# A change to a kernel

A Trainium2 kernel in raw Bass. Each change is traced through the code before it is run; then its result is given, and at the end why.

## The inputs

From the reference program:

~~~python
D_MODEL = 1024
BATCH = 1
SEQ = 256
DEPTH = 2
N_MIXERS = 2
HEAD_DIM = 64
N_HEADS = D_MODEL // HEAD_DIM
N_RWKV = (DEPTH + 1) // 2
N_MOBA = DEPTH // 2
DECAY_LORA = max(32, int(round(1.8 * D_MODEL ** 0.5 / 32)) * 32)
AAA_LORA = max(32, int(round(1.8 * D_MODEL ** 0.5 / 32)) * 32)
GATE_LORA = max(32, int(round(0.6 * D_MODEL ** 0.8 / 32)) * 32)
GN_EPS = HEAD_DIM * 1e-5
MOBA_BLOCK = 256
MOBA_TOPK = 3
Q_CHUNK = 128
ROPE_THETA = 10000.0
D_FF = -(-8 * D_MODEL // (3 * 256)) * 256
ALPHA = (2 * DEPTH) ** 0.25
BETA = (8 * DEPTH) ** -0.25
LN_EPS = 1e-5
DEPTH_2 = 4
N_MIXERS_2 = 3
N_A_LAYERS = (DEPTH_2 + 2) // 3
N_B_LAYERS = (DEPTH_2 + 1) // 3
N_C_LAYERS = DEPTH_2 // 3
RMS_EPS = 1e-6
CONV_W = 3
NA_HEAD_DIM = 64
NA_HEADS = D_MODEL // NA_HEAD_DIM
GRID_W = 64
NA_MAX_ROWS = 8
NA_COLS = 16
NA_QCOLS = 16
NA_SPAN = NA_QCOLS + NA_COLS
HYENA_ORDER = 2
HYENA_BANDS = 16
HYENA_EMB = 1 + 2 * HYENA_BANDS
HYENA_FILTER_HIDDEN = 64
HYENA_DECAY_TARGET = 1e-2
def setup_inputs(seed=0):
    out = dict(first_inputs(seed))
    for name, value in second_inputs(seed + 1).items():
        if name != "x":
            out[name + "_2"] = value
    return out
def setup_inputs(seed=0):
    import zlib
    import numpy as np
    out = dict(_drawn_inputs(seed))
    spreads = {}
    factors = {'rwkv_w1': 3.936,
     'rwkv_w2': 3.85,
     'rwkv_a0': 2.766,
     'rwkv_k_k': 3.86,
     'rwkv_gn_b': 5.739,
     'b_q_norm_g_2': 8.0,
     'b_k_norm_g_2': 8.0,
     'b_rpb_2': 36.557,
     'c_short_b_2': 6.875,
     'c_f_b1_2': 8.0,
     'c_f_b2_2': 8.0,
     'c_f_freq_2': 8.0}
    for name, (base, spread) in spreads.items():
        noise = np.random.default_rng([zlib.crc32(name.encode()), seed]).standard_normal(out[name].shape)
        drawn = base * np.exp(spread * noise) if base else spread * noise
        out[name] = __import__('jax').numpy.asarray(drawn.astype(out[name].dtype))
    for name, factor in factors.items():
        out[name] = (out[name] * factor).astype(out[name].dtype)
    return out
~~~

## The kernel

This version passes the check below. Parts that the changes do not touch are left out, as marked.

~~~python
from contextlib import ExitStack, contextmanager
import numpy as np
import concourse.bass as bass
from concourse import mybir
F32 = mybir.dt.float32
F32R = mybir.dt.float32r
BF16 = mybir.dt.bfloat16
U32 = mybir.dt.uint32
ALU = mybir.AluOpType
ACT = mybir.ActivationFunctionType
AX_X = mybir.AxisListType.X
P = 128
SEQ, D = 256, 1024
TT, KT = SEQ // P, D // P
HEADS, HD = 16, 64
PAIRS = HEADS // 2
FF = 2816
FK = FF // P
FB = FF // 256
SLOTS = 4
# ... lines 21 to 39 left out
IN_Q, OUT_Q, FFN_Q = 3 * D // 512 * 4, KT, FB * 4 + FK
LAYERS = ("rwkv", "ffn", "moba", "ffn", "conv", "ffn", "near", "ffn", "hyena", "ffn", "conv", "ffn")
# ... lines 42 to 44 left out
        self.engine, self.count, self.inside = engine, {}, None
# ... lines 46 to 54 left out
        before = dict(self.count)
# ... lines 56 to 63 left out
def program(nc, A, out, layers=LAYERS):
    ctx = ExitStack()
    quarters = sum(FFN_Q if kind == "ffn" else IN_Q + OUT_Q for kind in layers)
    def keep(name, shape, dtype=F32):
        return ctx.enter_context(nc.sbuf_tensor(name, shape, dtype))
    def sem(name):
        return ctx.enter_context(nc.semaphore(name))
    def scope(*tensors):
        with ExitStack() as s:
            return [s.enter_context(nc.sbuf_tensor(n, shape, (dtype or [F32])[0])) for n, shape, *dtype in tensors]
# ... lines 74 to 76 left out
    wlo = keep("w_lo", [P, SLOTS, QW], F32R)
    ah, al = scope(("operand_hi", [P, KT, SEQ], F32R), ("operand_lo", [P, KT, SEQ], F32R))
# ... lines 79 to 82 left out
    taps = keep("taps_sb", [P, 2, 3, KT])
# ... lines 84 to 89 left out
    acc = ctx.enter_context(nc.psum_tensor("acc", [P, 4, 512], F32))
    aux = ctx.enter_context(nc.psum_tensor("aux", [P, 4, 512], F32))
    with ExitStack() as s:
        def rwkv(name, shape, dtype=F32):
            return s.enter_context(nc.sbuf_tensor(name, shape, dtype))
# ... lines 95 to 104 left out
        DCOL = rwkv("decay_col", [P, KT])
# ... lines 106 to 109 left out
        VEC, L1, L2, LW, LA, MU = scope(
            ("vec_rw", [P, 3, D]), ("l1_rw", [P, KT, 2 * LORA + GLORA]), ("l2_rw", [LORA + 1, 2, D]),
            ("lora_w", [LORA + 1, SEQ]), ("lora_a", [LORA + 1, SEQ]), ("mu_sb", [P, 6, KT]))
# ... lines 113 to 125 left out
    with ExitStack() as s:
        def attend(name, shape, dtype=F32):
            return s.enter_context(nc.sbuf_tensor(name, shape, dtype))
        QTOK, KTOK, VTOK = attend("q_at", [P, TT, D]), attend("k_at", [P, TT, D]), attend("v_at", [P, TT, D])
        QT, KTT2 = attend("q_turned", [P, KT, SEQ]), attend("k_turned_at", [P, KT, SEQ])
        PR, PT = attend("probs_at", [P, 2, TT, 2, SEQ]), attend("probs_turned", [P, 2, TT, SEQ])
        ROT = attend("rot_at", [P, TT, 512])
        SUMS, NMAX, RSUM = attend("sums_at", [P, TT, HEADS]), attend("nmax_at", [P, TT, HEADS]), attend("rsum_at", [P, TT, HEADS])
# ... lines 134 to 138 left out
    OH, OL, CT, ZT, CV, YT = scope(
        ("conv_hi", [P, KT, SEQ], F32R), ("conv_lo", [P, KT, SEQ], F32R), ("c_conv", [P, KT, SEQ]),
        ("z_conv", [P, KT, SEQ]), ("conv_out", [P, KT, SEQ]), ("y_conv", [P, KT, SEQ]))
    HV, HX1, HX2, HF, FR, EO, WIN, SKIP, RN, DFT, IDFT, EMBT, FW, FW3, TAPS3, FCOL, H1, ARG, ONES = scope(
# ... lines 143 to 145 left out
        ("f_w12", [FHID, 2, FHID]), ("f_w3_sb", [FHID, 2 * D]), ("taps3_sb", [P, 4, 3 * KT]), ("f_cols", [FHID, 3]),
# ... lines 147 to 151 left out
    w_lo = [sem(f"w_lo{s}") for s in range(SLOTS)]
    w_used = [sem(f"w_used{s}") for s in range(SLOTS)]
    m = {n: sem(n) for n in (
# ... lines 155 to 163 left out
        "in_done", "qk_square", "qk_summed", "qk_done", "qk_turned", "qk_copied", "scores_ready", "max_ready", "probs_ready", "probs_normed",
# ... lines 165 to 173 left out
    def nth(q, at=None):
        n = q // SLOTS + 1
        return n if at is None else at[0] * (at[1] // SLOTS) + n
    start = {}
    total = 0
    for n, kind in enumerate(layers):
        start[n] = total
        total += FFN_Q if kind == "ffn" else IN_Q + OUT_Q
    block = ctx.enter_context(nc.Block())
    @block.sync
    def _(sp):
        sp.dma_start(MU[:], A["mu"]).then_inc(m["x_in"], 16)
        sp.dma_start(XT[:, 0:4, :], A["xT"][:, 0:4, :]).then_inc(m["x_in"], 16)
        sp.dma_start(XT[:, 4:KT, :], A["xT"][:, 4:KT, :]).then_inc(m["x2_in"], 16)
# ... lines 188 to 191 left out
        with sp.Fori(0, rest) as i:
            for s in range(SLOTS):
                sp.wait_ge(w_lo[s], i + 1)
                sp.dma_start(raw[:, s, :], A["weights"][bass.ds(i * SLOTS + (SLOTS + s), 1)].rearrange("q p n -> (q p) n"))\
                  .then_inc(w_full[s], 16)
        for q in range((rest + 1) * SLOTS, quarters):
            sp.wait_ge(w_lo[q % SLOTS], nth(q) - 1)
# ... lines 199 to 204 left out
    def _(pe):
        due = Tally(pe)
        def part_tokens(q, i, pair, t):
            s = (q + i) % SLOTS
            for kk in range(2):
                kt = 2 * i + kk
                for x, w in PE_PASSES:
                    mm = pe.matmul(acc[:, 2 * pair + t, :], (ah, al)[x][:, kt, t * P:(t + 1) * P],
                                   W[w][:, s, kk * 512:(kk + 1) * 512],
                                   start=(kt == 0 and (x, w) == (0, 0)), stop=(kt == KT - 1 and (x, w) == (1, 0)))
            return mm
        def block_tokens(q, pair, at=None, operand_half=None):
            for i in range(4):
                if operand_half and i % 2 == 0:
                    operand_half()
                pe.wait_ge(w_lo[(q + i) % SLOTS], nth(q + i, at))
                for t in range(TT):
                    mm = part_tokens(q, i, pair, t)
                mm.then_inc(w_used[(q + i) % SLOTS], 1)
        def first_block(q, src, turn_after):
            turn(src, 0)
            for t in range(TT):
                for i in range(4):
                    if i % 2 == 0:
                        pe.wait_ge(m["operand_ready"], due(m["operand_ready"]))
                    if t == 0:
                        pe.wait_ge(w_lo[(q + i) % SLOTS], nth(q + i))
                    mm = part_tokens(q, i, 0, t)
                    if t == TT - 1:
                        mm.then_inc(w_used[(q + i) % SLOTS], 1)
                    elif i == turn_after:
                        turn(src, 1)
        def block_channels(q, pair, operand_waits=False, after={}):
            for i in range(4):
# ... lines 239 to 241 left out
                pe.wait_ge(w_lo[s], nth(q + i))
                for kk in range(2):
                    kt = 2 * i + kk
                    for c in range(4):
                        for x, w in PE_PASSES:
                            mm = pe.matmul(acc[:, 2 * pair + c // 2, (c % 2) * SEQ:(c % 2 + 1) * SEQ],
                                           W[w][:, s, kk * 512 + c * P:kk * 512 + (c + 1) * P], (ah, al)[x][:, kt, :],
                                           start=(kt == 0 and c % 2 == 0 and (x, w) == (0, 0)),
                                           stop=(kt == KT - 1 and c % 2 == 1 and (x, w) == (1, 0)), skip_group_check=True)
                mm.then_inc(w_used[s], 1)
                if i in after:
                    after[i]()
        def project(q, tiles, hi, lo, before, first=0):
            steps = [(kt, t) for t in (first, 1 - first) for kt in range(4)]
            steps += [(kt, t) for kt in range(4, tiles - 4) for t in range(TT)]
            steps += [(kt, t) for t in range(TT) for kt in range(tiles - 4, tiles)]
            seen = set()
            for kt, t in steps:
                s = (q + kt) % SLOTS
                if (kt, t) in before:
                    before[kt, t]()
                if kt not in seen:
                    pe.wait_ge(w_lo[s], nth(q + kt))
                for c in range(2):
                    for x, w in PE_PASSES:
                        mm = pe.matmul(acc[:, 2 * t + c, :], (hi, lo)[x][:, kt, t * P:(t + 1) * P],
                                       W[w][:, s, c * 512:(c + 1) * 512],
                                       start=(kt == 0 and (x, w) == (0, 0)), stop=(kt == tiles - 1 and (x, w) == (1, 0)))
                if kt in seen:
                    mm.then_inc(w_used[s], 1)
                elif kt == tiles - 1:
                    mm.then_inc(m["half_done"], 1)
                seen.add(kt)
# ... lines 275 to 277 left out
        def turn(src, t, ready=1):
            if ready:
                pe.wait_ge(m["token_ready"], due(m["token_ready"], ready))
            for kt in range(KT):
                mm = pe.transpose(aux[:, 2 * t + kt // 4, (kt % 4) * P:(kt % 4 + 1) * P], src[:, t, kt * P:(kt + 1) * P], ident[:])
                if kt % 4 == 3:
                    mm.then_inc(m["turned"], 1)
        def rwkv(q):
            def lora1(lo, hi, bank, src):
                for kt in range(KT):
                    mm = pe.matmul(aux[0:hi - lo, bank, 0:SEQ], L1[:, kt, lo:hi], src[:, kt, :],
                                   start=(kt == 0), stop=(kt == KT - 1))
# ... lines 290 to 319 left out
            for t in range(TT):
                for c in range(2):
                    mm = pe.matmul(acc[:, 2 * t + c, :], LA[:, t * P:(t + 1) * P], L2[:, 1, c * 512:(c + 1) * 512], start=True, stop=True)
            mm.then_inc(m["lora2_ready"], 1)
            for t, banks in enumerate((aux, acc)):
# ... lines 325 to 330 left out
            for k in range(KT):
# ... lines 332 to 336 left out
            bank = lambda c, b: (acc, aux)[c][:, b, :]
# ... lines 338 to 341 left out
            def turn_group(n, g):
                for k in range(2):
                    for t in range(TT):
                        mm = pe.transpose(acc[:, (0, 1, 3, 2)[n], k * SEQ + t * P:k * SEQ + (t + 1) * P],
# ... lines 346 to 451 left out
            for t in range(TT):
                for c in range(2):
                    cs = slice(c * 512, (c + 1) * 512)
                    pe.matmul(acc[:, 2 * t + c, :], SG[:, t * P:(t + 1) * P], G2[:, cs], start=True, stop=False)
                    mm = pe.matmul(acc[:, 2 * t + c, :], SGb[:, t * P:(t + 1) * P], G2b[:, cs], start=False, stop=True)
# ... lines 457 to 459 left out
            project(q + IN_Q, KT, ah, al, operand_steps())
# ... lines 461 to 476 left out
        def attention(q, near):
# ... lines 478 to 484 left out
            def scores(p):
                for t in range(TT):
                    keys = SEQ if near else (t + 1) * P
                    for h in range(2):
                        of = slice(h * HD, (h + 1) * HD)
                        mm = pe.matmul(aux[:, h, t * SEQ:t * SEQ + keys], QT[of, p, t * P:(t + 1) * P], KTT2[of, p, 0:keys],
                                       start=True, stop=False, skip_group_check=True)
                    for h in range(2):
                        if near:
                            cs = slice((TT - TT * t) * GRID_W, (TT - TT * t) * GRID_W + SEQ)
                            pe.matmul(aux[:, h, t * SEQ:(t + 1) * SEQ], IDR[:], BIASH[:, 2 * p + h, cs], start=False, stop=False,
                                      skip_group_check=True)
                            mm = pe.matmul(aux[:, h, t * SEQ:(t + 1) * SEQ], IDR[:], BIASL[:, 2 * p + h, cs], start=False, stop=True,
                                           skip_group_check=True)
                        else:
                            mm = pe.matmul(aux[:, h, t * SEQ + t * P:t * SEQ + (t + 1) * P], identb[:, 0:P], CAUSAL[:],
                                           start=False, stop=True, skip_group_check=True)
                mm.then_inc(m["scores_ready"], 1)
            def turn_probs(p):
                for t in range(TT):
                    pe.wait_ge(m["probs_normed"], due(m["probs_normed"]))
                for h in range(2):
                    for t in range(TT):
                        for k in range(TT if near else t + 1):
                            mm = pe.transpose(aux[:, 2 + h, k * SEQ + t * P:k * SEQ + (t + 1) * P], PR[:, p % 2, t, h, k * P:(k + 1) * P], ident[:])
                    mm.then_inc(m["probs_turned"], 1)
            def values(p):
                pe.wait_ge(m["probs_copied_a"], due(m["probs_copied_a"]))
                pe.wait_ge(m["probs_copied_v"], due(m["probs_copied_v"]))
                for k in range(TT):
                    seen_by = slice(0 if near else k * P, SEQ)
                    for h in range(2):
                        of = slice(h * HD, (h + 1) * HD)
                        mm = pe.matmul(aux[of, 2, seen_by], VTOK[:, k, (2 * p + h) * HD:(2 * p + h + 1) * HD], PT[:, h, k, seen_by],
                                       start=(k == 0), stop=(k == TT - 1), skip_group_check=True)
                mm.then_inc(m["o_ready"], 1)
            def project_part(kt, t):
                s = (q + IN_Q + kt) % SLOTS
                if t == 0:
                    pe.wait_ge(m["operand_ready"], due(m["operand_ready"]))
                    pe.wait_ge(w_lo[s], nth(q + IN_Q + kt))
                for c in range(2):
                    for x, w in PE_PASSES:
                        mm = pe.matmul(acc[:, 2 * t + c, :], (ah, al)[x][:, kt, t * P:(t + 1) * P], W[w][:, s, c * 512:(c + 1) * 512],
                                       start=(kt == 0 and (x, w) == (0, 0)), stop=(kt == KT - 1 and (x, w) == (1, 0)))
                if t == TT - 1:
                    mm.then_inc(w_used[s], 1)
                elif kt == KT - 1:
                    mm.then_inc(m["half_done"], 1)
            for j in range(6):
# ... lines 535 to 540 stand in the diff
                    first_block(q, tok if near else X, 1 if near else 3)
                if j == 3:
                    pe.wait_ge(m["qk_done"], due(m["qk_done"], 2))
                    turn_qk(QTOK)
                if j == 4:
                    pe.wait_ge(m["qk_done"], due(m["qk_done"], 2))
                    pe.wait_ge(m["qk_copied"], due(m["qk_copied"], 4))
                    turn_qk(KTOK)
            if near:
                due(m["in_done"], 4)
                pe.wait_ge(m["ident_r_set"], due(m["ident_r_set"]))
# ... lines 552 to 572 stand in the diff
            for j in range(6):
                if j >= 2:
                    freed = m["c_done"] if j < 4 else m["z_done"]
                    pe.wait_ge(freed, due(freed))
                block_channels(q + 4 * j, j % 2, operand_waits=(j == 0))
            ready = lambda: pe.wait_ge(m["conv_lo_done"], due(m["conv_lo_done"]))
            project(q + IN_Q, KT, OH, OL, {(0, 0): ready, (0, 1): ready})
        def hyena(q):
            def mlp(k):
                if k:
                    pe.wait_ge(m["mlp_done"], due(m["mlp_done"]))
                weights, x = (FW[:, 1, :], H1) if k else (FW[0:EMB, 0, :], EMBT)
                pe.matmul(aux[0:FHID, 0, 0:SEQ], weights, x[:], start=True, stop=True).then_inc(m["mlp_ready"], 1)
            def taps(r, pairs):
                t, d = r // 2, r % 2
                if r >= pairs:
                    pe.wait_ge(m["filt_done"], due(m["filt_done"]))
                for c in range(2):
                    mm = pe.matmul(aux[:, 2 * (r % pairs) + c, :], H1[:, t * P:(t + 1) * P], FW3[:, d * D + c * 512:d * D + (c + 1) * 512],
                                   start=True, stop=True)
                mm.then_inc(m["filt_ready"], 1)
            def freq(k, pairs):
# ... lines 595 to 622 left out
            def dft(r):
                f, c = r // 2, r % 2
                for part, mat in enumerate((f, 2 + f)):
                    for t in range(TT):
                        mm = pe.matmul(acc[:, 2 * (r % 2) + part, :], DFT[:, t, mat, :], HV[:, t, c * 512:(c + 1) * 512],
# ... lines 628 to 645 left out
            for n in range(ORDER):
# ... lines 647 to 657 left out
                for t in range(TT):
                    for c in range(2):
                        if (t, c) == (0, 1):
                            pe.wait_ge(m["dft_done"], due(m["dft_done"]))
                        for f in range(4):
                            mm = pe.matmul(acc[:, 2 * t + c, :], IDFT[:, f, t * P:(t + 1) * P], FR[:, f, c * 512:(c + 1) * 512],
# ... lines 664 to 678 left out
            project(q + IN_Q, KT, ah, al, operand_steps())
        for n, kind in enumerate(layers):
            {"rwkv": rwkv, "ffn": lambda q: ffn(q, n > LAYER_NORMS), "moba": lambda q: attention(q, False), "near": lambda q: attention(q, True),
             "conv": conv, "hyena": hyena}[kind](start[n])
    @block.scalar
    def _(act):
        due = Tally(act)
        def split(q, at=None):
            s = q % SLOTS
            act.wait_ge(w_full[s], 16 * nth(q) if at is None else at[0] * (16 * at[1] // SLOTS) + 16 * nth(q))
            if q >= SLOTS:
                act.wait_ge(w_used[s], nth(q - SLOTS, at))
            act.activation(whi[:, s, :], raw[:, s, :], ACT.Copy).then_inc(w_hi[s], 1)
        def ahead(q, n, at=None):
            for k in range(n):
                if q + k + SLOTS < quarters:
                    split(q + k + SLOTS, at)
# ... lines 696 to 703 left out
        def residual(n, q):
            more = n < len(layers) - 1
            rms = more and n >= LAYER_NORMS - 1
            def square(t):
# ... lines 708 to 711 left out
                act.activation(tok[:, t, :], X[:, t, :], ACT.Square, accum_out=stat[:, 56 + t:57 + t]).then_inc(m["square_ready"], 1)
# ... lines 713 to 731 left out
        def rwkv(q):
            def copy_out(dst, c, q):
                act.wait_ge(w_used[q % SLOTS], nth(q))
                for t in range(TT):
                    last = act.activation(dst[:, t, c * 512:(c + 1) * 512], acc[:, 2 * c + t, :], ACT.Copy)
# ... lines 737 to 741 left out
            def project_out(dst, q, mixes_between):
                for c in range(2):
                    ahead(q + 4 * c, 4)
                    if c and mixes_between is not None:
                        act.wait_ge(w_used[(q + 7) % SLOTS], nth(q + 7))
# ... lines 747 to 750 left out
            for h in range(2):
                split(q + h)
                mix_hi(0, h)
            split(q + 2)
            split(q + 3)
# ... lines 756 to 766 left out
            for dst, src in ((DEC, aux), (IC, acc)):
# ... lines 768 to 772 left out
            for t in range(TT):
                act.wait_ge(m["cum_ready"], due(m["cum_ready"]))
                for dst, b, sign in zip(DECAYS[t], (0, 0, 2), (1.0, -1.0, 1.0)):
                    if t == 0 and b:
                        act.wait_ge(m["k_done"], due(m["k_done"]))
                    act.activation(dst.rearrange("p (c n) -> p c n", c=2), (aux, acc)[t][:, b:b + 2, :], ACT.Exp, scale=sign)\
                       .then_inc(m["exp_ready"], 1)
            act.wait_ge(m["span_ready"], due(m["span_ready"]))
            act.activation(DCOL[:], aux[:, 0, 0:KT], ACT.Exp).then_inc(m["exp_ready"], 1)
            bank = lambda c, b: (acc, aux)[c][:, b, :]
            def turned_group(n):
                act.wait_ge(m["group_turned"], due(m["group_turned"]))
                act.activation(ART[:, :, :, 1 - n, :], acc[:, n, :].rearrange("p (k t n) -> p k t n", k=2, t=TT), ACT.Copy)\
# ... lines 786 to 816 left out
            ahead(q + IN_Q, OUT_Q - 4)
        def ffn(q, before_near):
            def silu(q, odd, pair, at=None):
                act.wait_ge(w_used[(q + 3) % SLOTS], nth(q + 3, at))
                for t in range(TT):
                    last = act.activation(SILU[:, odd, t, :], acc[:, 2 * pair + t, 0:256], ACT.Silu)
# ... lines 823 to 831 left out
                    silu(q + 4 + 4 * b, 1 - b, 1 - b, (i, 8))
                    hidden_hi(HH[:, bass.ds(i * 4 + 2 * b, 2), :], b)
            hidden_hi(HH[:, FK - 2:FK, :], 0)
            if not before_near:
                ahead(q + FB * 4, FK - 4)
                return
            for k in range(FK - 4):
                ahead(q + FB * 4 + k, 1)
                if k < PAIRS:
                    act.wait_ge(m["bias_masked"], due(m["bias_masked"]))
                    act.activation(BIASH[:, 2 * k:2 * k + 2, :], BIAS[:, 2 * k:2 * k + 2, :], ACT.Copy).then_inc(m["bias_hi_ready"], 1)
        def attention(q, near):
            grid = lambda x: x.rearrange("p (g n) -> p g n", n=GRID_W)
            def copy_turned(dst, backwards):
                for b in range(4):
                    act.wait_ge(m["qk_turned"], due(m["qk_turned"]))
                    for kk in range(2):
                        src = aux[:, b, kk * SEQ:(kk + 1) * SEQ]
                        if backwards:
                            last = act.activation(grid(dst[:, 2 * b + kk, :]), grid(src)[:, :, ::-1], ACT.Copy)
                    if not backwards:
                        last = act.activation(dst[:, 2 * b:2 * b + 2, :], aux[:, b, :], ACT.Copy)
# ... lines 854 to 860 stand in the diff
                    dst = (QTOK, KTOK)[j // 2]
                    act.activation(dst[:, :, (j % 2) * 512:(j % 2 + 1) * 512], acc[:, 2 * (j % 2):2 * (j % 2) + 2, :], ACT.Copy)
                    if j:
                        act.wait_ge(m["qk_summed"], due(m["qk_summed"]))
                    act.activation(ROT[:], acc[:, 2 * (j % 2):2 * (j % 2) + 2, :], ACT.Square).then_inc(m["qk_square"], 1)
                if j == 3:
                    copy_turned(QT, near)
                if j == 4:
                    copy_turned(KTT2, False)
            def exponentials(p):
                act.wait_ge(m["max_ready"], due(m["max_ready"]))
                for t in range(TT):
                    keys = SEQ if near else (t + 1) * P
                    for h in range(2):
                        n = 2 * p + h
                        last = act.activation(PR[:, p % 2, t, h, 0:keys], aux[:, h, t * SEQ:t * SEQ + keys], ACT.Exp, bias=NMAX[:, t, n:n + 1],
                                              accum_out=SUMS[:, t, n:n + 1])
                    last.then_inc(m["probs_ready"], 1)
            def copy_probs():
                act.wait_ge(m["probs_turned"], due(m["probs_turned"]))
                due(m["probs_turned"])
                if near:
                    act.activation(PT[:, 0], aux[:, 2, :].rearrange("p (k n) -> p k n", k=TT), ACT.Copy).then_inc(m["probs_copied_a"], 1)
                else:
                    act.activation(PT[:, 0, 0, :], aux[:, 2, 0:SEQ], ACT.Copy)
                    act.activation(PT[:, 0, 1, P:SEQ], aux[:, 2, SEQ + P:2 * SEQ], ACT.Copy).then_inc(m["probs_copied_a"], 1)
            def output_hi(p):
# ... lines 888 to 901 stand in the diff
                if j < 2:
                    act.wait_ge(w_used[(q + 4 * j + 3) % SLOTS], nth(q + 4 * j + 3))
                    act.activation(CT[:, 4 * j:4 * j + 4, :].rearrange("p (b k) n -> p b (k n)", b=2), acc[:, 2 * j:2 * j + 2, :], ACT.Copy)\
                       .then_inc(m["c_done"], 1)
                if j >= 4:
                    act.wait_ge(m["y_done"], due(m["y_done"]))
                    act.activation(OH[:, 4 * (j - 4):4 * (j - 3), :], YT[:, 4 * (j - 4):4 * (j - 3), :], ACT.Copy).then_inc(m["conv_hi_done"], 1)
            ahead(q + IN_Q, OUT_Q - 4)
        def hyena(q):
            def sine():
                act.wait_ge(m["arg_ready"], due(m["arg_ready"]))
                act.activation(H1[:], ARG[:, 0, :], ACT.Sin).then_inc(m["mlp_done"], 1)
            def absolute(filt, h):
                if h == 0:
                    act.wait_ge(m["tap0_joined"], due(m["tap0_joined"], 2))
                for x in TAPS[filt][2 * h:2 * h + 2]:
                    act.activation(x, x, ACT.Abs).then_inc(m["filt_abs"], 1)
            two = lambda x: x.rearrange("p (c n) -> p c n", c=2)
            def freq(k, pairs):
                act.wait_ge(m["freq_ready"], due(m["freq_ready"]))
                b = 2 * freq_pair(k, pairs)
# ... lines 923 to 953 left out
            ahead(q + IN_Q, OUT_Q - 4)
        for n, kind in enumerate(layers):
            {"rwkv": rwkv, "ffn": lambda q: ffn(q, "near" in layers[n + 1:n + 2]), "moba": lambda q: attention(q, False),
             "near": lambda q: attention(q, True), "conv": conv, "hyena": hyena}[kind](start[n])
            residual(n, start[n] + (FFN_Q if kind == "ffn" else IN_Q + OUT_Q))
    @block.vector
    def _(dve):
        due = Tally(dve)
        def split(q, at=None):
            s = q % SLOTS
            dve.wait_ge(w_hi[s], nth(q, at))
            dve.tensor_tensor(wlo[:, s, :], raw[:, s, :], whi[:, s, :].bitcast(F32), ALU.subtract).then_inc(w_lo[s], 1)
        def ahead(q, n, at=None):
            for k in range(n):
                if q + k + SLOTS < quarters:
                    split(q + k + SLOTS, at)
        def used(q, at=None):
            dve.wait_ge(w_used[q % SLOTS], nth(q, at))
# ... lines 972 to 987 left out
        def residual(n, q):
# ... lines 989 to 993 left out
            def add(t):
                if t == 0:
                    dve.wait_ge(m["half_done"], due(m["half_done"]))
                else:
                    used(q - 1)
                cols = X[:, t, :].rearrange("p (c n) -> p c n", c=2)
                if layer_norm:
                    last = dve.scalar_tensor_tensor(out=cols, in0=cols, scalar=ALPHA, in1=acc[:, 2 * t:2 * t + 2, :], op0=ALU.mult, op1=ALU.add)
                else:
                    last = dve.tensor_tensor(cols, cols, acc[:, 2 * t:2 * t + 2, :], ALU.add)
# ... lines 1004 to 1074 left out
        def rwkv(q):
# ... lines 1076 to 1100 left out
            split(q)
            half_lo(0, 0)
            mix(0, 0, 1)
            split(q + 1)
            half_lo(0, 1)
            dve.wait_ge(m["mix_ready"], due(m["mix_ready"], 2))
            split(q + 2)
            split(q + 3)
# ... lines 1109 to 1156 left out
            bank = lambda c, b: (acc, aux)[c][:, b, :]
# ... lines 1158 to 1183 left out
            def turned_group():
                for n, dst in enumerate((KTT, BTT)):
                    dve.wait_ge(m["group_turned"], due(m["group_turned"], 3 - 2 * n))
                    for e in range(2):
                        of = slice(e * HD, (e + 1) * HD)
                        last = dve.tensor_copy(dst[of, e:GROUP:2, :], acc[of, 3 - n, :].rearrange("p (k n) -> p k n", k=2))
# ... lines 1190 to 1232 left out
            for t in range(TT):
                cols = tok[:, t, :].rearrange("p (c n) -> p c n", c=2)
                dve.tensor_tensor(cols, cols, acc[:, 2 * t:2 * t + 2, :], ALU.mult).then_inc(m["token_ready"], 1)
            both_operands()
            ahead(q + IN_Q, OUT_Q - 4)
        def ffn(q, before_near):
            def hidden(odd, pair):
                dve.wait_ge(m["silu_ready"], due(m["silu_ready"]))
                for t in range(TT):
                    dve.tensor_tensor(HM[:, odd, t, :], SILU[:, odd, t, :], acc[:, 2 * pair + t, 256:512], ALU.mult).then_inc(m["hidden_ready"], 1)
# ... lines 1243 to 1252 left out
                    hidden_lo(HL[:, ks, :], HH[:, ks, :], b, m["hidden_lo"])
            hidden_lo(HL[:, FK - 2:FK, :], HH[:, FK - 2:FK, :], 0, m["hidden_last"])
            if not before_near:
                ahead(q + FB * 4, FK - 4)
                return
            def masked(k):
                rows = BIAS[:, 2 * k:2 * k + 2, :].rearrange("p h (r n) -> p (h r) n", n=GRID_W)
                dve.tensor_tensor(rows, rows, wide(BMASK[:], [P, 2 * BIAS_ROWS, GRID_W], 1), ALU.add).then_inc(m["bias_masked"], 1)
            dve.wait_ge(m["bias_in"], due(m["bias_in"], 16 * (1 + 2 * BIAS_ROWS)))
            masked(0)
            for k in range(FK - 4):
                ahead(q + FB * 4 + k, 1)
                if k < PAIRS:
                    if k + 1 < PAIRS:
                        masked(k + 1)
                    dve.wait_ge(m["bias_hi_ready"], due(m["bias_hi_ready"]))
                    hs = slice(2 * k, 2 * k + 2)
                    dve.tensor_tensor(BIASL[:, hs, :], BIAS[:, hs, :], BIASH[:, hs, :].bitcast(F32), ALU.subtract).then_inc(m["bias_ready"], 1)
        def attention(q, near):
            if near:
                dve.wait_ge(m["near_in"], due(m["near_in"], 16 * 2))
# ... lines 1274 to 1280 stand in the diff
                dst, cs, banks = (QTOK, KTOK, VTOK)[j // 2], slice((j % 2) * 512, (j % 2 + 1) * 512), acc[:, 2 * (j % 2):2 * (j % 2) + 2, :]
                if j >= 4:
                    dve.tensor_copy(dst[:, :, cs], banks).then_inc(m["in_done"], 1)
                elif near:
                    own = dst[:, :, cs].rearrange("p t (h d) -> p t h d", d=HD)
                    dve.wait_ge(m["qk_square"], due(m["qk_square"]))
                    dve.tensor_reduce(stat[:, 0:16], ROT[:].rearrange("p t (h d) -> p (t h) d", d=HD), AX_X, ALU.add).then_inc(m["qk_summed"], 1)
                    dve.wait_ge(m["qk_summed"], due(m["qk_summed"]))
                    dve.tensor_scalar(stat[:, 0:16], stat[:, 0:16], 1.0 / HD, RMS_EPS, ALU.mult, ALU.add).then_inc(m["ms_ready"], 1)
                    ahead(q + 4 * j + 4, 1)
                    dve.wait_ge(m["rstd_ready"], due(m["rstd_ready"]))
                    for t in range(TT):
                        last = dve.tensor_tensor(own[:, t], own[:, t], wide(rstd[:, 8 * t:8 * t + 8], [P, 8, HD], 2), ALU.mult)
                    last.then_inc(m["in_done"], 1)
                    dve.wait_ge(m["in_done"], due(m["in_done"]))
                    for t in range(TT):
                        last = dve.tensor_tensor(own[:, t], own[:, t], wide(QG[:, 2 - j // 2, :], [P, 8, HD], 1), ALU.mult)
                    last.then_inc(m["qk_done"], 1)
                    dve.wait_ge(m["qk_done"], due(m["qk_done"]))
                else:
                    for t in range(TT):
# ... lines 1302 to 1308 left out
                    last.then_inc(m["in_done"], 1)
                    dve.wait_ge(m["in_done"], due(m["in_done"]))
# ... lines 1311 to 1313 left out
            due(m["in_done"], 2)
            grid = lambda x: x.rearrange("p (g n) -> p g n", n=GRID_W)
            def maxima(p):
                dve.wait_ge(m["scores_ready"], due(m["scores_ready"]))
                both = aux[:, 0:2, :].rearrange("p h (t k) -> p h t k", t=TT)
                if near:
                    last = dve.tensor_reduce(NMAX[:, :, 2 * p:2 * p + 2].rearrange("p t h -> p h t"), both, AX_X, ALU.max, negate=True)
                else:
                    for t in range(TT):
                        last = dve.tensor_reduce(NMAX[:, t, 2 * p:2 * p + 2], both[:, :, t, 0:(t + 1) * P], AX_X, ALU.max, negate=True)
                last.then_inc(m["max_ready"], 1)
            def normed(p):
                for t in range(TT):
                    keys = SEQ if near else (t + 1) * P
                    dve.wait_ge(m["probs_ready"], due(m["probs_ready"]))
                    step(dve.reciprocal(RSUM[:, t, 2 * p:2 * p + 2], SUMS[:, t, 2 * p:2 * p + 2]))
                    for h in range(2):
                        n = 2 * p + h
                        last = dve.tensor_scalar(PR[:, p % 2, t, h, 0:keys], PR[:, p % 2, t, h, 0:keys], RSUM[:, t, n:n + 1], None, ALU.mult)
                    last.then_inc(m["probs_normed"], 1)
            def copy_probs():
                dve.wait_ge(m["probs_turned"], due(m["probs_turned"], 2))
                if near:
                    last = dve.tensor_copy(PT[:, 1], aux[:, 3, :].rearrange("p (k n) -> p k n", k=TT))
                else:
                    dve.tensor_copy(PT[:, 1, 0, :], aux[:, 3, 0:SEQ])
                    last = dve.tensor_copy(PT[:, 1, 1, P:SEQ], aux[:, 3, SEQ + P:2 * SEQ])
                last.then_inc(m["probs_copied_v"], 1)
            def output_lo(p):
                dve.wait_ge(m["hi_ready"], due(m["hi_ready"]))
# ... lines 1344 to 1360 stand in the diff
                ahead(q + 4 * j, 4)
                banks = acc[:, 2 * (j % 2):2 * (j % 2) + 2, :]
                ks = range(4 * (j % 2), 4 * (j % 2) + 4)
                part = lambda x: x[:, ks[0]:ks[-1] + 1, :]
                pairs = lambda x: part(x).rearrange("p (b k) n -> p b (k n)", b=2)
                if j >= 2:
                    used(q + 4 * j + 3)
                if j in (2, 3):
                    dve.wait_ge(m["c_done"], due(m["c_done"]))
                    dve.tensor_tensor(pairs(ZT), pairs(CT), banks, ALU.mult).then_inc(m["z_done"], 1)
                    dve.wait_ge(m["z_done"], due(m["z_done"]))
                    for k in ks:
                        last = dve.tensor_scalar(CV[:, k, :], ZT[:, k, :], tap(1, k), None, ALU.mult)
                    step(last)
                    for k in ks:
                        last = dve.scalar_tensor_tensor(out=CV[:, k, 1:SEQ], in0=ZT[:, k, 0:SEQ - 1], scalar=tap(0, k), in1=CV[:, k, 1:SEQ],
                                                        op0=ALU.mult, op1=ALU.add)
                    step(last)
                    for k in ks:
                        last = dve.scalar_tensor_tensor(out=CV[:, k, 0:SEQ - 1], in0=ZT[:, k, 1:SEQ], scalar=tap(2, k), in1=CV[:, k, 0:SEQ - 1],
                                                        op0=ALU.mult, op1=ALU.add)
                    step(last)
# ... lines 1383 to 1386 left out
            ahead(q + IN_Q, OUT_Q - 4)
        def hyena(q):
# ... lines 1389 to 1409 left out
            def convolve(j):
                used(q + 4 * j + 3)
                if j >= 2:
                    dve.wait_ge(m["cv_turned"], due(m["cv_turned"]))
                src = lambda c: acc[:, 2 * (j % 2) + c // 2, (c % 2) * SEQ:(c % 2 + 1) * SEQ]
# ... lines 1415 to 1441 left out
            for n in range(ORDER):
                for r in range(4):
                    f, c = r // 2, r % 2
                    cs = slice(c * 512, (c + 1) * 512)
                    re, im = acc[:, 2 * (r % 2), :], acc[:, 2 * (r % 2) + 1, :]
# ... lines 1447 to 1464 left out
                for t in range(TT):
                    dve.wait_ge(m["idft_ready"], due(m["idft_ready"]))
                    step(dve.tensor_tensor(two(tok[:, t, :]), acc[:, 2 * t:2 * t + 2, :], two(RN[:]), ALU.mult))
# ... lines 1468 to 1478 left out
            ahead(q + IN_Q, OUT_Q - 4)
        convs = 0
        for n, kind in enumerate(layers):
# ... lines 1482 to 1484 left out
            else:
                {"rwkv": rwkv, "ffn": lambda q: ffn(q, "near" in layers[n + 1:n + 2]), "moba": lambda q: attention(q, False),
                 "near": lambda q: attention(q, True), "hyena": hyena}[kind](start[n])
            residual(n, start[n] + (FFN_Q if kind == "ffn" else IN_Q + OUT_Q))
    @block.gpsimd
    def _(pool):
        due = Tally(pool)
# ... lines 1492 to 1511 left out
        for k, what in enumerate(first_loads):
            pool.wait_ge(w_used[k % SLOTS], k // SLOTS + 1)
# ... lines 1514 to 1544 left out
        def load_bias(q):
            load(BMASK[:], A["near_mask"][:, 0, 0:GRID_W], m["bias_in"])
            rpb = A["rpb"]
            for k in range(2 * BIAS_ROWS):
# ... lines 1549 to 1551 left out
                pool.wait_ge(w_used[(q + 5 * k) % SLOTS], nth(q + 5 * k))
# ... lines 1553 to 1561 left out
        def near():
# ... lines 1563 to 1585 left out
        def norms(n):
# ... lines 1587 to 1595 left out
            operands = sum({"rwkv": 8, "hyena": 8, "moba": 4 + PAIRS, "near": 4 + PAIRS}.get(kind, 4) for kind in layers[:n + 1])
# ... lines 1597 to 1602 left out
        ahead_of = {"moba": load_moba, "near": load_near, "hyena": load_hyena}
        inside = {"rwkv": rwkv, "near": near, "hyena": hyena}
        for n, kind in enumerate(layers):
            if kind in inside:
                inside[kind]()
            if n + 1 < len(layers):
# ... lines 1609 to 1611 left out
                if "near" in layers[n + 3:n + 4]:
# ... lines 1613 to 1633 left out
    both = np.stack([np.concatenate([cos, cos], 1), np.concatenate([-sin, sin], 1)], 1)
# ... lines 1635 to 1662 left out
def layout(x, **w):
# ... lines 1664 to 1669 left out
    def mixer(w_in, w_out):
        quarters.extend([column_blocks(w_in), w_out.reshape(KT, P, D)])
    def gated(w_in):
        b, c, u = np.split(w_in, 3, axis=1)
# ... lines 1674 to 1688 left out
    a["xT"] = x[0].T.reshape(KT, P, SEQ).transpose(1, 0, 2)
    a["mu"] = w["rwkv_mu"][0].reshape(6, KT, P).transpose(2, 0, 1)
    lora1 = np.concatenate([w["rwkv_w1"][0], w["rwkv_a1"][0], w["rwkv_g1"][0]], axis=1)
    a["lora1"] = lora1.reshape(KT, P, -1).transpose(1, 0, 2)
# ... lines 1693 to 1699 left out
    a["taps"] = w["a_conv_w_2"].reshape(2, 3, KT, P).transpose(3, 0, 1, 2)
# ... lines 1701 to 1703 left out
    a["taps3"] = np.concatenate([w["c_short_w_2"][0], w["c_short_b_2"]]).reshape(4, 3 * KT, P).transpose(2, 0, 1)
# ... lines 1705 to 1719 left out
~~~

## The check

Each version is built for the chip and then run in the instruction-level simulator with its race detector on. The run must end, and the outputs must be finite and agree with the reference within bounds. A version can fail by a data race, a semaphore race, a deadlock, NaN or inf, wrong values, a read of memory that it has not written, or a refusal by the build. The simulator fills memory that was never written with NaN and refuses most reads of bytes that still belong to an earlier tile.

## Change 1, to the kernel above

~~~diff
--- before.py
+++ after.py
@@ -535,6 +535,8 @@
                 if j >= 2:
                     freed = m["qk_square"] if near else m["in_done"]
                     pe.wait_ge(freed, due(freed))
+                if j == 5:
+                    break
                 if j:
                     block_tokens(q + 4 * j, j % 2)
                 else:
@@ -552,21 +554,38 @@
                 pe.wait_ge(m["bias_ready"], due(m["bias_ready"], PAIRS))
             else:
                 pe.wait_ge(m["causal_set"], due(m["causal_set"]))
+            def last_block(i):
+                s = (q + 20 + i) % SLOTS
+                pe.wait_ge(w_lo[s], nth(q + 20 + i))
+                for t in range(TT):
+                    mm = part_tokens(q + 20, i, 1, t)
+                mm.then_inc(w_used[s], 1)
+            last_block(0)
             pe.wait_ge(m["qk_copied"], due(m["qk_copied"], 4))
             scores(0)
-            pe.wait_ge(m["in_done"], due(m["in_done"], 2))
-            for p in range(PAIRS):
+            last_block(1)
+            last_block(2)
+            pe.wait_ge(m["probs_ready"], due(m["probs_ready"], TT))
+            scores(1)
+            turn_probs(0)
+            last_block(3)
+            pe.wait_ge(m["in_done"], due(m["in_done"]))
+            values(0)
+            for p in range(1, PAIRS):
                 pe.wait_ge(m["probs_ready"], due(m["probs_ready"], TT))
                 if p + 1 < PAIRS:
                     scores(p + 1)
-                if p:
-                    project_part(p - 1, 0)
                 turn_probs(p)
-                if p:
+                project_part(p - 1, 0)
+                if p == 1:
+                    pe.wait_ge(m["in_done"], due(m["in_done"]))
+                if p - 1 < KT - 4:
                     project_part(p - 1, 1)
                 values(p)
-            for t in range(TT):
-                project_part(PAIRS - 1, t)
+            project_part(KT - 4, 1)
+            project_part(KT - 1, 0)
+            for kt in range(KT - 3, KT):
+                project_part(kt, 1)
         def conv(q):
             for t in range(TT):
                 turn(tok, t)
@@ -854,7 +873,7 @@
                     last.then_inc(m["qk_copied"], 1)
             if near:
                 act.activation(IDR[:], ident[:], ACT.Copy).then_inc(m["ident_r_set"], 1)
-            for j in range(6):
+            for j in range(5):
                 ahead(q + 4 * j, 4)
                 if near and j < 4:
                     act.wait_ge(w_used[(q + 4 * j + 3) % SLOTS], nth(q + 4 * j + 3))
@@ -888,14 +907,18 @@
                 act.wait_ge(m["o_ready"], due(m["o_ready"]))
                 src = grid(aux[:, 2, 0:SEQ])
                 act.activation(grid(ah[:, p, :]), src[:, :, ::-1] if near else src, ACT.Copy).then_inc(m["hi_ready"], 1)
+            ahead(q + 20, 1)
             exponentials(0)
+            ahead(q + 21, 2)
             for p in range(PAIRS):
+                copy_probs()
                 if p + 1 < PAIRS:
                     exponentials(p + 1)
-                copy_probs()
+                if p == 0:
+                    ahead(q + 23, 1)
+                output_hi(p)
                 if 1 <= p <= OUT_Q - 4:
                     split(q + IN_Q + p - 1 + SLOTS)
-                output_hi(p)
         def conv(q):
             for j in range(6):
                 ahead(q + 4 * j, 4)
@@ -1274,7 +1297,7 @@
                 step(dve.tensor_scalar(QG[:, 2, :], QG[:, 0, :], HD ** -0.5, None, ALU.mult))
             else:
                 dve.wait_ge(m["moba_in"], due(m["moba_in"], 16))
-            for j in range(6):
+            for j in range(5):
                 split_already = 1 if near and 1 <= j <= 4 else 0
                 ahead(q + 4 * j + split_already, 4 - split_already)
                 used(q + 4 * j + 3)
@@ -1344,17 +1367,24 @@
                 src = grid(aux[:, 2, 0:SEQ])
                 dve.tensor_tensor(grid(al[:, p, :]), src[:, :, ::-1] if near else src, grid(ah[:, p, :]).bitcast(F32), ALU.subtract)\
                    .then_inc(m["operand_ready"], 1)
+            ahead(q + 20, 1)
             maxima(0)
+            ahead(q + 21, 1)
             normed(0)
+            ahead(q + 22, 1)
             for p in range(PAIRS):
                 if p + 1 < PAIRS:
                     maxima(p + 1)
                 copy_probs()
                 if p + 1 < PAIRS:
                     normed(p + 1)
+                if p == 0:
+                    used(q + 23)
+                    dve.tensor_copy(VTOK[:, :, 512:1024], acc[:, 2:4, :]).then_inc(m["in_done"], 1)
+                    ahead(q + 23, 1)
+                output_lo(p)
                 if 1 <= p <= OUT_Q - 4:
                     split(q + IN_Q + p - 1 + SLOTS)
-                output_lo(p)
         def conv(q, layer):
             tap = lambda n, k: taps[:, layer, n, k:k + 1]
             for j in range(6):
~~~

### Trace

1. The hunks, in order.
 - PE block loop: breaks at `j == 5`, after the `freed` wait.
 - PE after the loop: adds `last_block(i)` (weight quarters q+20..q+23, acc banks 2 and 3, `w_lo`, `w_used`), interleaved with `scores` (aux 0,1), `turn_probs` (aux 2,3) and `values` (aux 2). The `in_done` wait is split in two. Inside the pair loop `project_part(p - 1, 0)` moves from before `turn_probs(p)` to after it, and the t=1 parts for kt 4..6 move to the end.
 - ACT loop: `range(5)`, with quarter splits spread out.
 - ACT pair loop: `copy_probs` before `exponentials(p + 1)`, `output_hi(p)` before the later split.
 - DVE loop: `range(5)`.
 - DVE pair loop: `ahead` calls spread out, the VTOK upper-half copy done at p=0, `output_lo(p)` before the later split.

2. acc banks 2,3 for the last block. Is j=3's content consumed before `last_block(0)` starts group kt=0? The `freed` wait still runs at j=5 before the break, the fourth such wait. For near that is `qk_square` at 4, incremented by the ACT Square of j=3's banks. For moba it is `in_done` at 4, incremented after the DVE work of j=3. `part_tokens(q + 20, i, 1, t)` gives `2 * pair + t` = 2 and 3, with kt running 0..7 over i=0..3, so start and stop fall correctly. Closed by the retained `pe.wait_ge(freed, due(freed))`.

3. Weight slots. At j=4 `ahead(q + 16, 4)` on ACT and DVE makes q+20..q+23, so all four `last_block` waits on `w_lo` can be met. Next, `ahead(q + 20, 1)` makes q+24 and needs `w_used` of q+20, incremented by `last_block(0)`. `ahead(q + 21, 2)` on ACT makes q+25 and q+26 after `last_block(1)` and `(2)`. DVE makes q+25 after `maxima(0)` and q+26 after `normed(0)`. q+27 follows `last_block(3)` on both. Each quarter is made once, with no gap: 24, 25, 26, 27, then `split(q + IN_Q + p - 1 + SLOTS)` gives 28..31 for p=1..4.

4. Is there a cycle around the first pair?
 - PE: `last_block(0)`, `scores(0)`, `last_block(1)`, `(2)`, then `probs_ready` at 2.
 - DVE: q+24 low half, then `maxima(0)`. ACT: q+24 high half, then `exponentials(0)`. Both are served.
 - DVE then waits for q+25, which ACT splits after the exponentials, once `last_block(1)` is done. `normed(0)` follows.
 - PE: `scores(1)`, `turn_probs(0)` with `probs_normed` at 2, `last_block(3)`, then `in_done` at 5, already met from j=4.
 - ACT: `copy_probs` at `probs_turned` 1, then `exponentials(1)` after DVE's `maxima(1)`.
 - DVE: `copy_probs` at `probs_turned` 2, `normed(1)`, `used(q + 23)`.
 - `values(0)` gets both copy signals. `output_hi(0)` gets `o_ready`, and `output_lo(0)` gets `hi_ready`. No cycle.

5. VTOK halves and `in_done`. `values(p)` reads columns from 128p, so p=0..3 lie in the j=4 half (count 5) and p=4..7 in the late half. DVE writes the late half from `acc[:, 2:4, :]` after `used(q + 23)` and increments to 6. PE waits for 6 at p==1, before `project_part(0, 1)` restarts banks 2,3. Banks 0,1 were read by the count-5 copy, waited for before `values(0)`. The near path first consumes 4 with `due(m["in_done"], 4)`, so the numbers agree. Closed.

6. PR and PT reuse. `exponentials(2)` rewrites `PR[:, 0]` on ACT at p=1, after `output_hi(0)` waited for `o_ready`. That increment follows `turn_probs(0)` on PE, where the Trainium skill's TensorE page has matmuls completing in program order. PT[:, 0] is rewritten by `copy_probs` at p=1, also after that `o_ready` wait. PT[:, 1] on DVE is rewritten after `hi_ready` in `output_lo(0)`. Closed.

7. aux bank 2. It holds transposed probabilities for h=0 and then the result of `values(p)`. That result is read by `output_hi(p)` (`src = grid(aux[:, 2, 0:SEQ])` on ACT) and by `output_lo(p)` on DVE, which ends in `operand_ready`. What now stops `turn_probs(1)` from writing `aux[:, 2 + h, ...]` before pair 0 is read?
 - Before the change, `project_part(p - 1, 0)` stood ahead of `turn_probs(p)` and ran `pe.wait_ge(m["operand_ready"], ...)` because t == 0. That wait covered both readers.
 - Now PE at p=1 runs: `probs_ready` at 4, `scores(2)`, `turn_probs(1)` with `probs_normed` at 3 and 4, and only then `project_part(0, 0)` with the `operand_ready` wait.

8. Could those waits imply the reads indirectly? `probs_ready` 3 and 4 come from `exponentials(1)`, which ACT issues before `output_hi(0)`. `probs_normed` 3 and 4 come from `normed(1)`, which DVE issues before its VTOK copy and `output_lo(0)`. `scores` contains no wait. Every signal PE needs can therefore arrive before either reader of aux 2 has run. After `values(0)`, PE can pass through `scores(2)` into the transposes while ACT is still waking on `o_ready`, and DVE additionally waits for `hi_ready`. No chain closes the gap.

9. Overlap in bytes for moba, the first attention layer. At p=1, `turn_probs` with h=0, k=0 writes `aux[:, 2, 0:128]` and `aux[:, 2, 128:256]`, on all 128 partitions. The readers take `aux[:, 2, 0:256]`, the same bytes. The race repeats for p=2..7 and in the near layer. The PSUM page also has a TensorE write beside a ScalarE or VectorE read in one bank and quadrant raising a collision, so even disjoint columns would not be safe.

10. Remaining places. aux 0,1: `scores(p + 1)` follows `probs_ready` for p, whose exponentials follow `maxima(p)` by `max_ready`, so it is ordered. At the tail, `project_part(4, 1)` increments `w_used` for its slot, `(7, 0)` increments `half_done`, then 5, 6, 7 finish. Four slots hold kt 4..7 together, and no later split is requested inside the pair loop. Banks 0,1 and 2,3 each start at kt=0 and stop at kt=7. Closed.

11. Weighing. Slots, counts and VTOK ordering hold, and no deadlock appears. The moved `project_part(p - 1, 0)` takes away the only wait that ordered the aux bank 2 readers before the next transposes. This is missing on every schedule, and is met first at p=1 of the moba layer. Wrong values could follow from it, but the race detector should report the unordered access first. The forecast is a data race on PSUM aux bank 2.

Verdict before the run: it fails with a data race (chance of passing: 3 in 100).

### Result

The version failed with a data race.

~~~text
PsumBankConflict: PSUM bank conflict (core 0): PE WRITE(aux) and the earlier Activation READ(aux) both use PSUM bank 6, partitions 0-31, and nothing orders them: the earlier instruction is Activation instruction #363 and engine PE is only synchronized with Activation instructions through #361.
Prior Instruction I-9221 : ACT Activation wait:S[o_ready]>=1 out=[dt.float32r@operand_hi_set:[[2048, 128], [1, 256]]] in=[dt.float32@aux_set+1024:[[2048, 128], [1, 256]], 0, 1, 0] func=ActivationFunctionType.Copy  update:S[hi_ready]++1
Current Instruction I-2609 :  PE Matmult wait:S[probs_normed]>=4 out=[dt.float32@aux_set+1024:[[2048, 128], [1, 128]]] in=[dt.float32@ident_sb_set:[[128, 128], [1, 128]], dt.float32@probs_at_set+1024:[[2048, 128], [1, 128]]] start_tensor_calc=True stop_tensor_calc=True is_transpose=True tile_size=(128, 128) tile_position=(0, 0) 
~~~

## Trying a fix

Steps 7 to 9 found this fault. Activation #363, waiting `o_ready`>=1, is `output_hi(0)`; PE, synchronized only through #361, starts `turn_probs(1)` after `probs_normed`>=4. Moving `project_part(p - 1, 0)` back restores the `operand_ready` wait before each pair's transposes.

~~~diff
--- before.py
+++ after.py
@@ -576,6 +576,6 @@
                 if p + 1 < PAIRS:
                     scores(p + 1)
+                project_part(p - 1, 0)
                 turn_probs(p)
-                project_part(p - 1, 0)
                 if p == 1:
                     pe.wait_ge(m["in_done"], due(m["in_done"]))
~~~

`operand_ready` comes from `output_lo(p - 1)`, itself behind `hi_ready`, so both readers of aux bank 2 finish before the transposes. No count changes. The risk is a cycle: DVE reaches `output_lo(0)` through `normed(1)`, `used(q + 23)` and the split of q+27, none of which needs `turn_probs(1)`. The bank 2,3 restart still follows the sixth `in_done`. A fault in left-out lines remains possible, but passing is likely. Chance of passing: 91 in 100.

The patched version passed the check.

The pass confirms that the `operand_ready` wait orders both readers of aux bank 2 before the transposes, and that no cycle or second fault shows under the check; the patched version was not run on a chip. The patch cures the fault. It gives up one moved line of the change: `turn_probs(p)` can no longer start ahead of pair p - 1's `operand_ready`. The rest of the change stays.

## Why change 1 failed

A TensorE write beside a ScalarE or VectorE read in one PSUM bank and quadrant needs an edge between them; the message shows the check enforcing this, and the Trainium skill's PSUM page calls the overlap a collision. Before the change, `project_part(p - 1, 0)` gave that edge by standing ahead of `turn_probs(p)`. A run on a chip could go wrong, because the hardware does not arbitrate: a colliding read can return wrong data, and pair 0's output can be overwritten before it is read. The failing version was not run on a chip.

The trace in hindsight. Steps 7 and 8 decided it.

Step 3 has one false detail: "`ahead(q + 16, 4)` on ACT and DVE makes q+20..q+23". In the near layer DVE has `split_already` at 1, so j=4 runs `ahead(q + 17, 3)` for q+21..q+23. q+20 is made at j=3 by `ahead(q + 4 * j + 4, 1)`. The conclusion that all four quarters exist stands.

The DVE reader in `output_lo` was equally unordered by the code, though the message names only the Activation read. The failing run stopped in the first attention layer, so it tested neither step 4 in the near layer nor the tail in step 10. The patched version ran through both layers and passed, which bears out the findings on slots, counts and the tail with the wait back in its place.

To carry over. When a call that contains a wait is moved past a write to a PSUM bank, list the earlier reads and writes by other engines in that bank and quadrant which the wait covered, and check that another wait or chain of waits still orders each of them before the write.
